# A change to a kernel

A Trainium2 kernel in Tile. Each change is traced through the code before it is run; then its result is given, and at the end why.

## The inputs

From the reference program:

~~~python
D_MODEL = 1024
BATCH = 1
SEQ = 512
DEPTH = 2
N_META = 16
CHUNK = 64
EPS = 1e-6
HG_HEADS = 4
HG_DIM = 128
HG_WIDTH = HG_HEADS * HG_DIM
RET_HEADS = 4
RET_DK = 32
RET_DV = 64
RET_QK_WIDTH = RET_HEADS * RET_DK
RET_V_WIDTH = RET_HEADS * RET_DV
ROPE_BASE = 10000.0
LRU_WIDTH = 256
LRU_BLOCKS = 4
LRU_BLOCK = LRU_WIDTH // LRU_BLOCKS
LRU_CONV = 4
LRU_C = 8.0
D_MIX = HG_WIDTH + RET_V_WIDTH + LRU_WIDTH
IN_SIZES = (HG_WIDTH, HG_WIDTH, HG_WIDTH, HG_WIDTH,
            RET_QK_WIDTH, RET_QK_WIDTH, RET_V_WIDTH, RET_V_WIDTH,
            LRU_WIDTH, LRU_WIDTH)
IN_COLS = sum(IN_SIZES)
IN_SPLITS = tuple(int(s) for s in np.cumsum(IN_SIZES)[:-1])
D_FF = 2816
FFN_CONV = 3
kernel_name = "hymba_hgrn2_retention_rglru_convffn"
_drawn_inputs = setup_inputs
def setup_inputs(seed: int = 0) -> dict:
    key = jax.random.key(seed)
    ks = jax.random.split(key, 24)
    f32 = jnp.float32
    def nrm(k, shape, scale):
        return scale * jax.random.normal(k, shape, f32)
    a_c = jax.random.uniform(ks[10], (DEPTH, LRU_WIDTH), f32, 0.9, 0.999)
    s = a_c ** (1.0 / LRU_C)
    return {
        "x": nrm(ks[0], (BATCH, SEQ, D_MODEL), 1.0),
        "meta_tokens": nrm(ks[1], (N_META, D_MODEL), 1.0),
        "norm_mix_g": 1.0 + nrm(ks[2], (DEPTH, D_MODEL), 0.02),
        "w_in": nrm(ks[3], (DEPTH, D_MODEL, IN_COLS), D_MODEL ** -0.5),
        "hg_lb_logits": nrm(ks[4], (DEPTH, HG_WIDTH), 0.1),
        "hg_norm_g": 1.0 + nrm(ks[5], (DEPTH, HG_DIM), 0.02),
        "ret_norm_g": 1.0 + nrm(ks[6], (DEPTH, RET_DV), 0.02),
        "lru_conv_w": nrm(ks[7], (DEPTH, LRU_CONV, LRU_WIDTH), LRU_CONV ** -0.5),
        "lru_conv_b": nrm(ks[8], (DEPTH, LRU_WIDTH), 0.01),
        "lru_gate_a_w": nrm(ks[9], (DEPTH, LRU_BLOCKS, LRU_BLOCK, LRU_BLOCK), LRU_BLOCK ** -0.5),
        "lru_gate_a_b": nrm(ks[11], (DEPTH, LRU_WIDTH), 0.01),
        "lru_gate_i_w": nrm(ks[12], (DEPTH, LRU_BLOCKS, LRU_BLOCK, LRU_BLOCK), LRU_BLOCK ** -0.5),
        "lru_gate_i_b": nrm(ks[13], (DEPTH, LRU_WIDTH), 0.01),
        "lru_lambda": jnp.log(s) - jnp.log1p(-s),
        "w_out": nrm(ks[14], (DEPTH, D_MIX, D_MODEL), D_MIX ** -0.5),
        "norm_ffn_g": 1.0 + nrm(ks[15], (DEPTH, D_MODEL), 0.02),
        "ffn_w_up": nrm(ks[16], (DEPTH, D_MODEL, 2 * D_FF), D_MODEL ** -0.5),
        "ffn_conv_w": nrm(ks[17], (DEPTH, FFN_CONV, 2 * D_FF), FFN_CONV ** -0.5),
        "ffn_conv_b": nrm(ks[18], (DEPTH, 2 * D_FF), 0.01),
        "ffn_w_down": nrm(ks[19], (DEPTH, D_FF, D_MODEL), D_FF ** -0.5),
        "final_norm_g": 1.0 + nrm(ks[20], (D_MODEL,), 0.02),
    }
def setup_inputs(seed=0):
    import zlib
    import numpy as np
    out = dict(_drawn_inputs(seed))
    spreads = {}
    factors = {'hg_lb_logits': 8.0,
     'hg_norm_g': 4.603,
     'ret_norm_g': 6.436,
     'lru_gate_a_b': 64.0,
     'lru_gate_i_b': 64.0,
     'norm_ffn_g': 2.734,
     'ffn_conv_b': 5.629,
     'final_norm_g': 8.699,
     'lru_conv_b': 5.655}
    for name, (base, spread) in spreads.items():
        noise = np.random.default_rng([zlib.crc32(name.encode()), seed]).standard_normal(out[name].shape)
        drawn = base * np.exp(spread * noise) if base else spread * noise
        out[name] = __import__('jax').numpy.asarray(drawn.astype(out[name].dtype))
    for name, factor in factors.items():
        out[name] = (out[name] * factor).astype(out[name].dtype)
    return out
~~~

## The kernel

This version passes the check below. Parts that the changes do not touch are left out, as marked.

~~~python
import math
from contextlib import ExitStack, nullcontext
import numpy as np
import concourse.bass as bass
import concourse.tile as tile
from concourse import mybir
from concourse._compat import with_exitstack
F32 = mybir.dt.float32
F32R = mybir.dt.float32r
I32 = mybir.dt.int32
AF = mybir.ActivationFunctionType
ALU = mybir.AluOpType
AX = mybir.AxisListType
PSUM = bass.MemoryType.PSUM
P = 128
D = 1024
KD = D // P
SEQ = 512
META = 16
T = SEQ + META
TP = 560
CH = 112
NCH = 5
DEPTH = 2
HH = 4
EPS = 1e-6
NIN = 26
NFF = 22
GROUPS = ((0, 7), (7, 14), (14, 22))
LRU_WAIT = 7.0
NORM_WAIT = 5.0
MAXH = 2
TB = 10
HP = {'h': 400, 'r': 400, 'n': 400, 'f': 400, 's': 400, 'w': 800}
RET_WAIT = 0.5
LEVEL_WAIT = 2.8
W_BT = 1.6
W_ST = 2.2
W_PV = 1.8
W_QX = 1.0
W_VC = 0.9
W_KT = 1.0
W_NH = 2.5
W_RN = 2.5
W_DIA = 0.8
W_VT = 0.5
H_WAIT = 1.5
B_WAIT = 4.0
FIRST = ('x04', 'x48', 'i', 'p', 'w', 'y08', 'w', 'w', 'k')
W_NB = 2.0
NWARM = 13
NWARM2 = 4
NWARM3 = 4
PRE0 = 0
CON_WAIT = 14.0
FIRST0 = 4
RW = CH + CH // 2
K_M1, K_M2, K_M4A, K_M4B, K_M8, K_M16A, K_M16B, NMK = 0, 56, 112, 168, 224, 280, 328, 376
HALVES = ((0, 264), (264, 264))
M_HQ, M_HF, M_HI, M_HG, M_RQ, M_RK, M_RV, M_RG, M_LX, M_LY = 0, 4, 8, 12, 16, 17, 18, 20, 22, 24
C_GMIX, C_GFFN, C_GFIN = 0, 8, 16
C_HGG, C_RETG = 24, 25
C_CW, C_CB, C_BA, C_BI = 26, 34, 36, 38
C_FW = 40
C_FB = C_FW + 3 * 2 * NFF
NPAR = C_FB + 2 * NFF
C_LAM, C_LB = 0, 2 * DEPTH
NPRE = C_LB + 4 * DEPTH
K_ID, K_CEN, K_DIAG, K_CAUS, K_KVM, K_HEAD, K_G112 = 0, 128, 256, 368, 480, 736, 740
NKON = 742
@with_exitstack
def hybrid_trunk_kernel(ctx, tc, x, w_in, w_out, w_up, w_down, par, pre_in, lru_w, kon, msk, rope, out):
    nc = tc.nc
    V, S, G, PE = nc.vector, nc.scalar, nc.gpsimd, nc.tensor
    const = ctx.enter_context(tc.tile_pool(name="const", bufs=1))
    wpool = ctx.enter_context(tc.tile_pool(name="wpool", bufs=4))
    apool = ctx.enter_context(tc.tile_pool(name="apool", bufs=8))
    tpool = ctx.enter_context(tc.tile_pool(name="tpool", bufs=1))
    ps_mm = ctx.enter_context(tc.tile_pool(name="ps_mm", bufs=4, space=PSUM))
    ps_mx = ctx.enter_context(tc.tile_pool(name="ps_mx", bufs=4, space=PSUM))
    uid = [0]
    def nm(s):
        uid[0] += 1
        return f"{s}_{uid[0]}"
    def big(tag="t", bufs=TB, shape=(P, TP), dt=F32):
        return tpool.tile(list(shape), dt, tag=tag, name=nm(tag), bufs=bufs)
    def half(tag="hs", bufs=4):
        return tpool.tile([P, 264], F32, tag=tag, name=nm(tag), bufs=bufs)
    clk = [0.0]
    live = []
    queued = []
    done = set()
    def mm(o, a, b, start=True, stop=True):
        PE.matmul(o, a, b, start=start, stop=stop)
        n = 1
        for d in b.shape[1:]:
            n *= d
        clk[0] += (n / 2400 + 0.003) if b.dtype == F32R else (4 * max(n, 64) / 2400 + 0.006)
    def tr(o, a, n=P):
        PE.transpose(o, a, ident[0:n, 0:n])
        clk[0] += 0.22
    def launch(key, gen, wait):
        queued.append([gen, clk[0] + wait, key])
    def tick():
        heads = sum(1 for m in live if m[2][0] == "h")
        for m in list(queued):
            if m[2][0] == "h":
                if heads >= MAXH:
                    continue
                heads += 1
            queued.remove(m)
            live.append(m)
        for m in list(live):
            if clk[0] >= m[1]:
                try:
                    with tc.high_priority(HP[m[2][0]]) if HP.get(m[2][0]) else nullcontext():
                        d = next(m[0])
                    m[1] = d + clk[0]
                except StopIteration:
                    live.remove(m)
                    done.add(m[2])
    def finish(key):
        while key not in done:
            clk[0] += 0.3
            tick()
    def mx():
        return ps_mx.tile([P, 512], F32, tag="mx", name=nm("mx"))
    hT = const.tile([P, KD, T], F32, tag="hT", name="hT")
    xh = const.tile([P, KD, T], F32R, tag="xh", name="xh")
    xl = const.tile([P, KD, T], F32R, tag="xl", name="xl")
    kc = const.tile([P, NKON], F32, tag="kc", name="kc")
    mk = const.tile([P, NMK], I32, tag="mk", name="mk")
    pr = [const.tile([P, NPAR], F32, tag=f"pr{l}", name=f"pr{l}") for l in range(DEPTH)]
    gw = [const.tile([P, 4, P], F32, tag=f"gw{l}", name=f"gw{l}") for l in range(DEPTH)]
    pre = const.tile([P, NPRE], F32, tag="pre", name="pre")
    mean0 = const.tile([P, 1], F32, tag="mean0", name="mean0")
    ones = const.tile([P, P], F32, tag="ones", name="ones")
    eps = const.tile([P, 1], F32, tag="eps", name="eps")
    one = const.tile([P, 1], F32, tag="one", name="one")
    neg = const.tile([P, 1], F32, tag="neg", name="neg")
    lbt = const.tile([P, 3, HH], F32, tag="lbt", name="lbt")
    lru_c = [const.tile([P, 2], F32, tag=f"lc{l}", name=f"lc{l}") for l in range(DEPTH)]
# ... lines 143 to 150 left out
    def hgrn_in(h):
        return [M_HF + h, M_HQ + h, M_HI + h]
    order_in = ([M_LX] + hgrn_in(0) + [M_LX + 1] + hgrn_in(1) + [M_RK, M_RQ, M_RV, M_RV + 1]
                + hgrn_in(2) + [M_LY, M_LY + 1] + hgrn_in(3) + [M_HG, M_RG, M_RG + 1, M_HG + 1, M_HG + 2, M_HG + 3])
    for l in range(DEPTH):
        for m in order_in:
            units.append((w_in[l, m], KD))
        for m in range(KD):
            units.append((w_out[l, m], KD))
        for g, (k0, k1) in enumerate(GROUPS):
            ups = [(w_up[l, c], KD) for j in range(k0, k1) for c in (j, NFF + j)]
            dns = [(w_down[l, m, :, a:b, :], b - a) for (a, b) in (GROUPS[g],) for m in range(KD)]
            if g > 0:
                prev = units[-KD:]
                del units[-KD:]
                units += ups[:2] + prev + ups[2:] + dns
            else:
                units += ups + dns
    raws, ready = {}, {}
    n_raw, n_prep, n_pop = [0], [0], [0]
    def fetch(upto):
        while n_raw[0] <= min(upto, len(units) - 1):
            i = n_raw[0]
            src, kn = units[i]
            r = wpool.tile([P, KD * P], F32, tag="raw", name=nm("raw"), bufs=3)
            nc.sync.dma_start(r[:, 0:kn * P].rearrange("p (k c) -> p k c", c=P), src)
            raws[i] = (r, kn)
            n_raw[0] += 1
    def prep(upto):
        while n_prep[0] <= min(upto, len(units) - 1):
            i = n_prep[0]
            fetch(i)
            r, kn = raws.pop(i)
            wh = wpool.tile([P, KD * P], F32R, tag="wh", name=nm("wh"))
            wl = wpool.tile([P, KD * P], F32R, tag="wl", name=nm("wl"))
            n = kn * P
            S.copy(wh[:, 0:n], r[:, 0:n])
            V.tensor_tensor(wl[:, 0:n], r[:, 0:n], wh[:, 0:n].bitcast(F32), op=ALU.subtract)
            ready[i] = (wh, wl)
            n_prep[0] += 1
            fetch(i + 2)
    def pop():
        i = n_pop[0]
        n_pop[0] += 1
        prep(i + 3)
        return ready.pop(i)
    def product(w, xs, t0, n, ks, ps, first, last):
        wh, wl = w
        for a, k in enumerate(ks):
            hi, lo = xs[k]
            c = slice(k * P, (k + 1) * P)
            mm(ps[:, 0:n], wh[:, c], hi[:, t0:t0 + n], start=(first and a == 0), stop=False)
            mm(ps[:, 0:n], wh[:, c], lo[:, t0:t0 + n], start=False, stop=False)
            mm(ps[:, 0:n], wl[:, c], hi[:, t0:t0 + n], start=False, stop=(last and a == len(ks) - 1))
            if a % 2 == 1:
                tick()
    def run_units(todo, xs, halves, ks=None, first=0, last=0, between=None, late=0):
        n = len(todo)
        ks = list(range(len(xs))) if ks is None else ks
        blocks = []
        i = 0
        while i < n:
            if i == 0 and first:
                b = min(first, n)
            elif last and i == n - last:
                b = last
            else:
                b = 1
            blocks.append(range(i, i + b))
            i += b
        for blk in blocks:
            ws = {}
            for hi_, (t0, cn) in enumerate(halves):
                split_k = late if (late and blk[0] == 0 and hi_ == 0) else 0
                held = {}
                for u in blk:
                    if u not in ws:
                        ws[u] = pop()
                    if len(todo[u]) > 3:
                        t0, cn = todo[u][3][hi_]
                    ps = ps_mm.tile([P, 512], F32, tag="mm", name=nm("mm"))
                    if split_k:
                        held[u] = ps
                        product(ws[u], xs, t0, cn, ks[:-split_k], ps, True, False)
                        continue
                    product(ws[u], xs, t0, cn, ks, ps, True, True)
                    if todo[u][0] is not None:
                        finish(todo[u][0])
                    todo[u][1](hi_, t0, cn, ps)
                for u in held:
                    product(ws[u], xs, t0, cn, ks[-split_k:], held[u], False, True)
                    todo[u][1](hi_, t0, cn, held[u])
                if len(blk) > 1 and between is not None:
                    between(blk, hi_)
            for u in blk:
                if todo[u][2] is not None:
                    todo[u][2]()
    def split(src, hi, lo):
        S.copy(hi, src)
        V.tensor_tensor(lo, src, hi.bitcast(F32), op=ALU.subtract)
    accs = {}
    def norm_sq(k, t0, n):
        if k in (0, KD - 1):
            a = half("acc", 2) if k == 0 else half("hs")
            accs.setdefault(t0, []).append(a)
            S.activation(a[:, 0:n], hT[:, k, t0:t0 + n], AF.Square)
            return
        a = accs[t0][0]
        sq = half("hs")
        S.activation(sq[:, 0:n], hT[:, k, t0:t0 + n], AF.Square)
        V.tensor_tensor(a[:, 0:n], a[:, 0:n], sq[:, 0:n], op=ALU.add)
    def rstd(terms, n):
        m = 2 if n <= 2 * P else 3
        w = n // m
        ps = mx()
        for a, t in enumerate(terms):
            for i in range(m):
                mm(ps[0:w, 8 * i + a:8 * i + a + 1], t[:, i * w:(i + 1) * w], mean0[:, 0:1])
        ss, sd, rs = (big("sm", 9, (P, 20)) for _ in range(3))
        V.tensor_reduce(ss[0:w, 0:m], ps[0:w, 0:8 * m].rearrange("p (i a) -> p i a", a=8)[:, :, 0:len(terms)],
                        axis=AX.X, op=ALU.add)
        S.activation(sd[0:w, 0:m], ss[0:w, 0:m], AF.Sqrt, bias=eps[0:w], scale=1.0)
        V.reciprocal(rs[0:w, 0:m], sd[0:w, 0:m])
        dg = half("dg", 2)
        V.tensor_tensor(dg[0:w, 0:n].rearrange("p (i t) -> p i t", t=w), ident[0:w, 0:w].unsqueeze(1).to_broadcast([w, m, w]),
                        rs[0:w, 0:m].unsqueeze(2).to_broadcast([w, m, w]), op=ALU.mult)
        return dg, w
    def spread(dgw, n):
        dg, w = dgw
        ps = mx()
        mm(ps[:, 0:n], ones[0:w, :], dg[0:w, 0:n])
        return ps[:, 0:n]
    def norm_rest(t0, n, emit):
        d = rstd(accs.pop(t0), n)
        yield W_NB
        rs = spread(d, n)
        for k in range(KD):
            emit(k, rs)
    def norm_emit(l, col, t0, n, k, rs):
        y = half("hs")
        V.scalar_tensor_tensor(y[:, 0:n], hT[:, k, t0:t0 + n], pr[l][:, col + k:col + k + 1], rs,
                               op0=ALU.mult, op1=ALU.mult)
        split(y[:, 0:n], xh[:, k, t0:t0 + n], xl[:, k, t0:t0 + n])
    def norm_split(l, col, t0, n):
        yield from norm_rest(t0, n, lambda k, rs: norm_emit(l, col, t0, n, k, rs))
    def norm_later(key, f, *a):
        launch(key, f(*a), NORM_WAIT if key[2] and key[0] == 'n' else 1.3)
    xs_norm = [(xh[:, k], xl[:, k]) for k in range(KD)]
    def pieces(t0, n):
        o, e = t0, t0 + n
        while o < e:
            c, q = divmod(o, CH)
            if q == 0 and e - o >= CH:
                k = (e - o) // CH
                yield c, k, 0, CH, o - t0
                o += k * CH
            else:
                m = min(CH - q, e - o)
                yield c, 1, q, m, o - t0
                o += m
    def hgrn_tiles(q0):
        d = {k: big() for k in ("P", "B", "A", "vT")}
        d["Q"] = big("rr", 3, (P, NCH, RW))
        G.memset(d["P"][:, T:TP], 1.0)
        G.memset(d["Q"][:, NCH - 1, T - (NCH - 1) * CH:CH], 0.0)
        if q0:
            G.memset(d["Q"][:, 0, 0:q0], 0.0)
        for k in ("B", "vT"):
            G.memset(d[k][:, T:TP], 0.0)
        return d
    def hgrn_evac(l, h, d):
        def f(i, t0, n, ps):
            S.activation(d["P"][:, t0:t0 + n], ps[:, 0:n], AF.Sigmoid)
            S.activation(d["B"][:, t0:t0 + n], ps[:, 0:n], AF.Sigmoid, scale=-1.0)
            if l > 0:
                S.activation(d["P"][:, t0:t0 + n], d["P"][:, t0:t0 + n], AF.Identity,
                             bias=lbt[:, 0, h:h + 1], scale=lbt[:, 1, h:h + 1])
        def q(i, t0, n, ps):
            sg = half("hs")
            S.activation(sg[:, 0:n], ps[:, 0:n], AF.Sigmoid)
            sc = lbt[:, 2, h:h + 1] if l > 0 else float(P ** -0.5)
            for c, k, o, m, at in pieces(t0, n):
                V.scalar_tensor_tensor(
                    d["Q"][:, c:c + k, o:o + m],
                    sg[:, at:at + k * m].rearrange("p (c t) -> p c t", t=m), sc,
                    ps[:, at:at + k * m].rearrange("p (c t) -> p c t", t=m), op0=ALU.mult, op1=ALU.mult)
        def v(i, t0, n, ps):
            S.copy(d["vT"][:, t0:t0 + n], ps[:, 0:n])
        return f, q, v
    def hgrn(l, h, d, on):
# ... lines 341 to 351 left out
        def mul(o, a, b):
            V.tensor_tensor(o, a, b, op=ALU.mult)
        def blocks(x, n, hb, which):
            return (x[:, :, 0:2 * n * hb].rearrange("p c (n two h) -> p c n two h", two=2, h=hb)[:, :, :, which, :])
        def decays(t, n, which):
            return t[:, :, 0:2 * n].rearrange("p c (n two) -> p c n two", two=2)[:, :, :, which]
        def grow(x, n, hb, t, which):
            o = blocks(x, n, hb, which)
            mul(o, o, decays(t, n, 1 - which).unsqueeze(3).to_broadcast([P, NCH, n, hb]))
        def scores(w):
            pp = (mx(), mx())
            for c in range(NCH):
                mm(pp[c // 3][0:CH, (c % 3) * w:(c % 3 + 1) * w], B[:, c * CH:(c + 1) * CH], rr[:, c, 0:w])
            return [(slice(0, 3), 3, pp[0][0:CH, 0:3 * w].rearrange("p (c w) -> p c w", w=w)),
                    (slice(3, 5), 2, pp[1][0:CH, 0:2 * w].rearrange("p (c w) -> p c w", w=w))]
        def put(cs, k, src, n, hb, m):
            o = blocks(sc[:, cs, :], n, hb, 1)
            V.copy_predicated(o, mk[0:CH, m:m + n * hb].rearrange("p (n h) -> p n h", h=hb).unsqueeze(1)
                              .to_broadcast([CH, k, n, hb]), src.rearrange("p c (n h) -> p c n h", h=hb))
        mul(a3, rr[:, :, 0:CH], p3)
        S.copy(rr[:, :, CH:RW].unsqueeze(3), blocks(a3, 56, 1, 1))
        yield W_DIA
        ss = scores(RW)
# ... lines 375 to 380 left out
        rr = big("rr", 3, (P, NCH, RW))
        S.copy(rr[:, :, 0:56].rearrange("p c (n h) -> p c n h", h=2), blocks(a3, 28, 2, 1))
        grow(a3, 28, 2, t2, 1)
        mul(t4, decays(t2, 28, 0), decays(t2, 28, 1))
        S.copy(rr[:, :, 112:168].rearrange("p c (n h) -> p c n h", h=4), blocks(a3, 14, 4, 1))
        mul(rr[:, :, 56:112].rearrange("p c (n h) -> p c n h", h=4), blocks(a3, 14, 4, 1),
            t2.rearrange("p c (n f) -> p c n f", f=4)[:, :, :, 1].unsqueeze(3).to_broadcast([P, NCH, 14, 4]))
        yield W_VT
        for c in range(NCH):
# ... lines 390 to 392 left out
            if c == 3:
                S.copy(vc[:, 0:4, :], pv[0:CH, :].rearrange("p (c e) -> p c e", e=P))
            if c == 4:
                S.copy(vc[:, 4, :], pv[0:CH, 0:P])
        yield LEVEL_WAIT
        ss = scores(168)
# ... lines 399 to 421 left out
        for cs, k, s_ in ss:
            put(cs, k, s_[:, :, 0:56], 7, 8, K_M8)
            put(cs, k, s_[:, :, 56:104], 3, 16, K_M16A)
            put(cs, k, s_[:, :, 104:152], 3, 16, K_M16B)
        def part(x, lo, hi, t, i):
            mul(x[:, :, lo:hi], x[:, :, lo:hi], t[:, :, i:i + 1].to_broadcast([P, NCH, hi - lo]))
        rr = big("rr", 3, (P, NCH, RW))
# ... lines 429 to 461 left out
        ss, sd, rs = (big("sm", 9, (P, 20))[0:CH] for _ in range(3))
        for o, sq, c0, k in parts:
# ... lines 464 to 472 left out
        for o, sq, c0, k in parts:
# ... lines 474 to 476 left out
        for _, sq, c0, k in parts:
# ... lines 478 to 482 left out
    def ret_evac(dst):
        def f(i, t0, n, ps):
            S.copy(dst[:, t0:t0 + n], ps[:, 0:n])
        return f
    swap = [(i + 16) % 32 for i in range(32)]
    def retention(l, kr, qr, vT, on):
# ... lines 489 to 519 left out
        R = None
        for c in range(NCH):
# ... lines 522 to 541 left out
            if c < NCH - 1:
# ... lines 543 to 549 left out
                R = Rn
# ... lines 551 to 557 left out
        sd, rs = (big("sm", 9, (P, 20))[0:CH] for _ in range(2))
        S.activation(sd, ss, AF.Sqrt, bias=eps[0:CH], scale=1.0 / 64)
        V.reciprocal(rs, sd)
        for i in range(3):
            g = 8 if i < 2 else 4
            o = osb[i][0:CH, 0:g * 64].rearrange("p (g e) -> p g e", e=64)
            V.tensor_tensor(o, o, rs[:, 8 * i:8 * i + g].unsqueeze(2).to_broadcast([CH, g, 64]), op=ALU.mult)
        yield W_RN
        for i in range(3):
            k = 2 if i < 2 else 1
            o = mx()
            for pair in range(2):
# ... lines 570 to 573 left out
            for pair in range(2):
                S.activation(on[pair][:, 2 * i * CH:2 * i * CH + n], o[:, pair * k * CH:pair * k * CH + n], AF.Copy,
                             scale=pr[l][:, C_RETG:C_RETG + 1])
    def lru_prep(l):
        lam = pre[:, C_LAM + 2 * l:C_LAM + 2 * l + 2]
        tt = const.tile([P, 5, 2], F32, tag=f"lp{l}", name=f"lp{l}")
        ng, w, z, z2, s = (tt[:, i, :] for i in range(5))
        V.tensor_scalar(ng, lam, -1.0, None, op0=ALU.mult)
        V.tensor_tensor(w, lam, ng, op=ALU.min)
        S.activation(w, w, AF.Exp)
        V.tensor_scalar(z, w, 2.0, None, op0=ALU.add)
        V.reciprocal(z, z)
        V.tensor_tensor(z, z, w, op=ALU.mult)
        V.tensor_tensor(z2, z, z, op=ALU.mult)
        V.tensor_scalar(s, z2, 1.0 / 17, 1.0 / 15, op0=ALU.mult, op1=ALU.add)
        for c in (13, 11, 9, 7, 5, 3, 1):
            V.tensor_tensor(s, s, z2, op=ALU.mult)
            V.tensor_scalar(s, s, 1.0 / c, None, op0=ALU.add)
        V.tensor_tensor(s, s, z, op=ALU.mult)
        V.tensor_scalar(ng, ng, 0.0, None, op0=ALU.max)
        V.scalar_tensor_tensor(s, s, 2.0, ng, op0=ALU.mult, op1=ALU.add)
        V.tensor_scalar(lru_c[l], s, 4.0, None, op0=ALU.mult)
    def lb_prep():
        a0, a1 = pre[:, C_LB:C_LB + 4], pre[:, C_LB + 4:C_LB + 8]
        tt = const.tile([P, 4, 4], F32, tag="lbp", name="lbp")
        m, e0, e1, r = (tt[:, i, :] for i in range(4))
        V.tensor_tensor(m, a0, a1, op=ALU.max)
        V.tensor_tensor(e0, a0, m, op=ALU.subtract)
        V.tensor_tensor(e1, a1, m, op=ALU.subtract)
        S.activation(e0, e0, AF.Exp)
        S.activation(e1, e1, AF.Exp)
        V.tensor_tensor(r, e0, e1, op=ALU.add)
        V.reciprocal(r, r)
        V.tensor_tensor(e0, e0, r, op=ALU.mult)
        V.tensor_tensor(e1, e1, r, op=ALU.mult)
        V.tensor_tensor(e1, e0, e1, op=ALU.add)
        V.tensor_tensor(lbt[:, 0, :], e1, e0, op=ALU.subtract)
        V.tensor_scalar(lbt[:, 1, :], lbt[:, 0, :], -1.0, 1.0, op0=ALU.mult, op1=ALU.add)
        V.tensor_scalar(lbt[:, 2, :], lbt[:, 1, :], float(P ** -0.5), None, op0=ALU.mult)
    def lru_evac(dst):
        def f(i, t0, n, ps):
            S.copy(dst[:, 3 + t0:3 + t0 + n], ps[:, 0:n])
        return f
    def lru(l, j, xp, on):
        p = pr[l]
        xc = big()
        cw = C_CW + 4 * j
        S.activation(xc[:, 0:T], xp[:, 3:3 + T], AF.Identity, bias=p[:, C_CB + j:C_CB + j + 1],
                     scale=p[:, cw + 3:cw + 4])
        for i in (2, 1, 0):
            V.scalar_tensor_tensor(xc[:, 0:T], xp[:, i:i + T], p[:, cw + i:cw + i + 1], xc[:, 0:T],
                                   op0=ALU.mult, op1=ALU.add)
        r, ig = big(), big()
        yield LRU_WAIT
        for (t0, n) in HALVES:
            for (dst, wi, bc) in ((r, 0, C_BA), (ig, 1, C_BI)):
                ps = mx()
                mm(ps[:, 0:n], gw[l][:, 2 * wi + j, :], xc[:, t0:t0 + n])
                S.activation(dst[:, t0:t0 + n], ps[:, 0:n], AF.Sigmoid, bias=p[:, bc + j:bc + j + 1], scale=1.0)
            yield 0.5
        th, rd = big(), big()
        S.activation(th[:, 0:T], r[:, 0:T], AF.Tanh, scale=lru_c[l][:, j:j + 1])
        V.tensor_tensor(ig[:, 0:T], ig[:, 0:T], xc[:, 0:T], op=ALU.mult)
        S.activation(r[:, 0:T], th[:, 0:T], AF.Identity, bias=one, scale=1.0)
        for (t0, n) in HALVES:
            V.reciprocal(rd[:, t0:t0 + n], r[:, t0:t0 + n])
        S.activation(th[:, 0:T], th[:, 0:T], AF.Sqrt)
        V.scalar_tensor_tensor(th[:, 0:T], th[:, 0:T], 2.0, rd[:, 0:T], op0=ALU.mult, op1=ALU.mult)
        V.tensor_tensor(th[:, 0:T], th[:, 0:T], ig[:, 0:T], op=ALU.mult)
        S.activation(rd[:, 0:T], rd[:, 0:T], AF.Identity, bias=neg, scale=2.0)
        V.tensor_tensor_scan(on[:, 0:T], rd[:, 0:T], th[:, 0:T], 0.0, op0=ALU.mult, op1=ALU.add)
    def silu_gate(on, hi, lo):
        def f(i, t0, n, ps):
            sg = half("hs")
            S.activation(sg[:, 0:n], ps[:, 0:n], AF.Sigmoid)
            V.tensor_tensor(sg[:, 0:n], sg[:, 0:n], ps[:, 0:n], op=ALU.mult)
            V.tensor_tensor(sg[:, 0:n], sg[:, 0:n], on[:, t0:t0 + n], op=ALU.mult)
            split(sg[:, 0:n], hi[:, t0:t0 + n], lo[:, t0:t0 + n])
        return f
    def gelu_gate(on, hi, lo):
        def f(i, t0, n, ps):
            y, q = half("hs"), half("hs")
            S.activation(q[:, 0:n], ps[:, 0:n], AF.Square, scale=math.sqrt(0.044715))
            V.scalar_tensor_tensor(y[:, 0:n], q[:, 0:n], 1.0, ps[:, 0:n], op0=ALU.add, op1=ALU.mult)
            S.activation(y[:, 0:n], y[:, 0:n], AF.Sigmoid, scale=2.0 * math.sqrt(2.0 / math.pi))
            V.tensor_tensor(y[:, 0:n], y[:, 0:n], ps[:, 0:n], op=ALU.mult)
            V.tensor_tensor(y[:, 0:n], y[:, 0:n], on[:, t0:t0 + n], op=ALU.mult)
            split(y[:, 0:n], hi[:, t0:t0 + n], lo[:, t0:t0 + n])
        return f
    def resid(m):
        def f(i, t0, n, ps):
            V.tensor_tensor(hT[:, m, t0:t0 + n], hT[:, m, t0:t0 + n], ps[:, 0:n], op=ALU.add)
        return f
    def layer(l):
        lastl = l == DEPTH - 1
        mg = [None] * KD
        plan = {}
        ons = [None] * KD
        def get_on(k):
            if ons[k] is None:
                ons[k] = big("on", 4, (P, T))
            return ons[k]
        def gate_evac(kind, k):
            def f(i, t0, n, ps):
                if mg[k] is None:
                    mg[k] = (apool.tile([P, T], F32R, tag="ah", name=nm("ah")),
                             apool.tile([P, T], F32R, tag="al", name=nm("al")))
                kind(get_on(k), *mg[k])(i, t0, n, ps)
            return f
        for h in range(HH):
            box = {}
            def lazy(j, h=h, box=box):
                def f(i, t0, n, ps):
                    if not box:
                        box["d"] = hgrn_tiles(14 if lastl else 0)
                        box["f"] = hgrn_evac(l, h, box["d"])
                    box["f"][j](i, t0, n, ps)
                return f
            def fin(h=h, box=box):
                def g():
                    yield from hgrn(l, h, box["d"], get_on(h))
                launch(("h", l, h), g(), H_WAIT)
            for j in range(3):
                plan[(M_HF, M_HQ, M_HI)[j] + h] = (None, lazy(j), fin if j == 2 else None)
            plan[M_HG + h] = (("h", l, h), gate_evac(silu_gate, h), None)
        rb = {}
        def keep(key, pad=0, z=0):
            def f(i, t0, n, ps):
                if key not in rb:
                    rb[key] = big()
                    if pad:
                        G.memset(rb[key][:, 0:pad], 0.0)
                    if z:
                        G.memset(rb[key][:, 0:z], 0.0)
                S.copy(rb[key][:, pad + t0:pad + t0 + n], ps[:, 0:n])
            return f
        def rfin():
            def g():
                yield 0.0
                yield from retention(l, rb["k"], rb["q"], [rb["v0"], rb["v1"]], [get_on(4), get_on(5)])
            launch(("r", l), g(), RET_WAIT)
        def lfin(j):
            def g():
                yield from lru(l, j, rb[f"x{j}"], get_on(6 + j))
            launch(("l", l, j), g(), 0.6)
        plan[M_RK], plan[M_RQ] = (None, keep("k"), None), (None, keep("q", z=14 if lastl else 0), None)
        plan[M_RV], plan[M_RV + 1] = (None, keep("v0"), None), (None, keep("v1"), rfin)
        for j in range(2):
            plan[M_LX + j] = (None, keep(f"x{j}", 3), lambda j=j: lfin(j))
            plan[M_RG + j] = (("r", l), gate_evac(silu_gate, 4 + j), None)
            plan[M_LY + j] = (("l", l, j), gate_evac(gelu_gate, 6 + j), None)
        hv = ((14, 258), (272, 256)) if lastl else HALVES
        for m in (M_RQ, M_RG, M_RG + 1, M_LY, M_LY + 1, *range(M_HQ + 1, M_HQ + HH), *range(M_HG, M_HG + HH)):
            plan[m] = (*plan[m], hv)
        run_units([plan[m] for m in order_in], xs_norm, HALVES, first=FIRST0 if l == 0 else 4)
        def resid_sq(m):
            def f(i, t0, n, ps):
                V.tensor_tensor(hT[:, m, t0:t0 + n], hT[:, m, t0:t0 + n], ps[:, 0:n], op=ALU.add)
                norm_sq(m, t0, n)
            return f
        def norm_next(blk, hi_):
            if KD - 1 in blk:
                norm_later(("n", l, hi_), norm_split, l, C_GFFN, *hv[hi_])
        run_units([(None, resid_sq(m), None) for m in range(KD)], mg, hv, ks=[0, 1, 2, 6, 7, 4, 5, 3],
                  first=4, last=4, between=norm_next)
        c0 = META if lastl else 0
        cn = T - c0
        hd = ((META, 256), (272, 256)) if lastl else HALVES
        act = {}
        def up_pair(j):
            us = {}
            def ev(key, m):
                w = C_FW + 3 * m
                def f(i, t0, n, ps):
                    if key not in us:
                        us[key] = (big(), big())
                        if c0 == 0:
                            G.memset(us[key][0][:, 0:2], 0.0)
                    u, c = us[key]
                    S.copy(u[:, 2 + t0:2 + t0 + n], ps[:, 0:n])
                    o = max(t0, c0)
                    S.activation(c[:, o - c0:t0 + n - c0], ps[:, o - t0:n], AF.Identity,
                                 bias=pr[l][:, C_FB + m:C_FB + m + 1], scale=pr[l][:, w + 2:w + 3])
                return f
            def conv(key, m):
                u, c = us[key]
                w = C_FW + 3 * m
                for i in (1, 0):
                    V.scalar_tensor_tensor(c[:, 0:cn], u[:, i + c0:i + c0 + cn], pr[l][:, w + i:w + i + 1],
                                           c[:, 0:cn], op0=ALU.mult, op1=ALU.add)
                return c
            def g_done():
                c = us["cg"] = conv("g", j)
                sg = big()
                S.activation(sg[:, 0:cn], c[:, 0:cn], AF.Sigmoid)
                V.tensor_tensor(c[:, 0:cn], c[:, 0:cn], sg[:, 0:cn], op=ALU.mult)
            def v_done():
                cv = conv("v", NFF + j)
                V.tensor_tensor(cv[:, 0:cn], cv[:, 0:cn], us["cg"][:, 0:cn], op=ALU.mult)
                ah = apool.tile([P, T], F32R, tag="ah", name=nm("ah"))
                al = apool.tile([P, T], F32R, tag="al", name=nm("al"))
                split(cv[:, 0:cn], ah[:, c0:T], al[:, c0:T])
                act[j] = (ah, al)
            return [(None, ev("g", j), g_done), (None, ev("v", NFF + j), v_done)]
        def down(g, evac, **kw):
            k0, k1 = GROUPS[g]
            run_units([(None, evac(m), None) for m in range(KD)], [act[k] for k in range(k0, k1)], hd, **kw)
        for g, (k0, k1) in enumerate(GROUPS):
            ups = [up_pair(j) for j in range(k0, k1)]
            if g == 0:
                run_units([u for p_ in ups for u in p_], xs_norm, hv, first=4)
            else:
                run_units(ups[0], xs_norm, hv)
                down(g - 1, resid)
                run_units([u for p_ in ups[1:] for u in p_], xs_norm, hv)
        def final(t0, n):
            ys = {}
            def emit(k, rs):
                if k % 2 == 0:
                    ys[0] = big("t", TB, (P, 2, 256))
                y = ys[0]
                V.scalar_tensor_tensor(y[:, k % 2, 0:n], hT[:, k, t0:t0 + n], pr[l][:, C_GFIN + k:C_GFIN + k + 1],
                                       rs, op0=ALU.mult, op1=ALU.mult)
                if k % 2 == 1:
                    nc.sync.dma_start(out[(k - 1) * P:(k + 1) * P, t0 - META:t0 - META + n]
                                      .rearrange("(j p) t -> p j t", p=P), y[:, :, 0:n])
            yield from norm_rest(t0, n, emit)
        def norm_after(blk, hi_):
            if KD - 1 not in blk:
                return
            if lastl:
                norm_later(("f", l, hi_), final, *hd[hi_])
            else:
                norm_later(("n", l + 1, hi_), norm_split, l + 1, C_GMIX, *hd[hi_])
        down(len(GROUPS) - 1, resid_sq, first=4, late=1, last=4, between=norm_after)
        if lastl:
            finish(("f", l, 1))
    with tc.manual_schedule(engines={mybir.EngineType.PE, mybir.EngineType.SP}):
        V.memset(eps, EPS)
        V.memset(one, 1.0)
        G.memset(mean0, 1.0 / D)
        G.memset(ones, 1.0)
        S.activation(neg, one, AF.Sqrt)
        V.memset(neg, -1.0)
        (a0, an), (b0, bn) = HALVES
        for w in FIRST:
            if w[0] == "x":
                k0, k1 = int(w[1]), int(w[2])
                nc.sync.dma_start(hT[:, k0:k1, a0:a0 + an], x[:, k0:k1, a0:a0 + an])
            elif w[0] == "y":
                k0, k1 = int(w[1]), int(w[2])
                nc.sync.dma_start(hT[:, k0:k1, b0:b0 + bn], x[:, k0:k1, b0:b0 + bn])
            elif w == "p":
                nc.sync.dma_start(pr[0], par[0])
            elif w == "w":
                fetch(n_raw[0])
            elif w == "i":
                nc.sync.dma_start(kc[:, 0:P], kon[:, 0:P])
            else:
                nc.sync.dma_start(kc[:, P:], kon[:, P:])
        ps = mx()
        def warm(n):
            for _ in range(n):
                PE.matmul(ps[:, 0:P], ones, ones, start=True, stop=True)
        warm(NWARM)
        with tc.high_priority(HP['w']) if HP['w'] else nullcontext():
            prep(PRE0)
        with tc.high_priority(HP['s']) if HP['s'] else nullcontext():
            terms = []
            for k in range(0, KD, 2):
                sq, tq = half("acc", 2), half("hs")
                S.activation(sq[:, 0:an], hT[:, k, a0:a0 + an], AF.Square)
                V.tensor_tensor(tq[:, 0:an], hT[:, k + 1, a0:a0 + an], hT[:, k + 1, a0:a0 + an], op=ALU.mult)
                V.tensor_tensor(tq[:, 0:an], tq[:, 0:an], sq[:, 0:an], op=ALU.add)
                terms.append(tq)
            d = rstd(terms, an)
            warm(NWARM2)
            rs = spread(d, an)
            warm(NWARM3)
            for k in range(KD):
                norm_emit(0, C_GMIX, a0, an, k, rs)
        def second_half():
            for k in range(KD):
                norm_sq(k, b0, bn)
            yield B_WAIT
            yield from norm_split(0, C_GMIX, b0, bn)
        def rest():
            yield CON_WAIT
            nc.sync.dma_start(gw[0], lru_w[0])
            nc.sync.dma_start(pre, pre_in)
            nc.sync.dma_start(mk, msk)
            for l in range(DEPTH):
                lru_prep(l)
            lb_prep()
            yield 60.0
            nc.sync.dma_start(gw[1], lru_w[1])
            nc.sync.dma_start(pr[1], par[1])
        launch(("n", 0, 1), second_half(), 0.0)
        launch(("c",), rest(), 0.0)
        for l in range(DEPTH):
            layer(l)
def _tables():
    kon = np.zeros((P, NKON), np.float64)
    kon[:, K_ID:K_ID + P] = np.eye(P)
    bd = np.kron(np.eye(2), np.ones((64, 64))) / 64
    kon[:, K_CEN:K_CEN + P] = np.eye(P) - bd
    kon[:CH, K_DIAG:K_DIAG + CH] = np.eye(CH)
    s, t = np.meshgrid(np.arange(CH), np.arange(CH), indexing="ij")
    kon[:CH, K_CAUS:K_CAUS + CH] = s <= t
    lg = np.log1p(-np.exp2(-5.0 - np.arange(4)))
    hd = np.arange(P) // 32
    g112 = np.exp(lg * CH)
    kon[:, K_KVM:K_KVM + 256] = (hd[:, None] == (np.arange(256) // 64)[None, :]) * g112[hd][:, None]
    kon[:, K_HEAD:K_HEAD + 4] = hd[:, None] == np.arange(4)[None, :]
    kon[:, K_G112] = g112[hd]
    msk = np.zeros((P, NMK), np.int32)
    t1, si = np.arange(CH), np.arange(CH)[:, None]
    def later(h, n):
        return t1[:2 * n * h][(t1[:2 * n * h] // h) % 2 == 1][None, :]
    for at, h, n in ((K_M1, 1, 56), (K_M2, 2, 28), (K_M8, 8, 7)):
        t = later(h, n)
# ... lines 895 to 910 left out
def _layout(a):
    f = {k: np.asarray(v) for k, v in a.items()}
    x = np.concatenate([f["meta_tokens"], f["x"][0]], axis=0)
    o = {"x": x.T.reshape(KD, P, T).transpose(1, 0, 2)}
    def tiles(w):
        l, k, m = w.shape
        return w.reshape(l, k // P, P, m // P, P).transpose(0, 3, 2, 1, 4)
# ... lines 918 to 921 left out
    def col(v):
        return v.reshape(-1, P).T
# ... lines 924 to 926 left out
    for l in range(DEPTH):
        p = par[l]
        p[:, C_GMIX:C_GMIX + 8] = col(f["norm_mix_g"][l])
        p[:, C_GFFN:C_GFFN + 8] = col(f["norm_ffn_g"][l])
        p[:, C_GFIN:C_GFIN + 8] = col(f["final_norm_g"])
# ... lines 932 to 942 left out
        p[:, C_FB:C_FB + 2 * NFF] = col(f["ffn_conv_b"][l])
        for wi, key in enumerate(("lru_gate_a_w", "lru_gate_i_w")):
            for b in range(4):
                q = (b % 2) * 64
# ... lines 947 to 950 left out
_INS = ["x", "w_in", "w_out", "w_up", "w_down", "par", "pre", "lru_w", "kon", "msk", "rope"]
def kernel(**inputs):
# ... lines 953 to 957 left out
    for name in _INS:
        a = np.ascontiguousarray(laid[name])
        arrays[f"in_{name}_dram"] = a
        args.append(nc.dram_tensor(f"in_{name}_dram", a.shape, mybir.dt.from_np(a.dtype), kind="ExternalInput").ap())
    args.append(nc.dram_tensor("out_0_dram", (D, SEQ), F32, kind="ExternalOutput").ap())
    with tile.TileContext(nc) as tc:
        hybrid_trunk_kernel(tc, *args)
    r = _run(nc, [arrays], core_ids=[0])
# ... lines 966 to 968 left out
~~~

## The check

Each version is built for the chip and then run in the instruction-level simulator with its race detector on. The run must end, and the outputs must be finite and agree with the reference within bounds. A version can fail by a data race, a semaphore race, a deadlock, NaN or inf, wrong values, a read of memory that it has not written, or a refusal by the build. The simulator fills memory that was never written with NaN and refuses most reads of bytes that still belong to an earlier tile. Tile gives a tile its slot at its first write; tiles of one tag take their slots in the order in which the code first writes them, while other ready work may be reordered; a deadlock over slots is found when the kernel is built.

## Change 1, to the kernel above

~~~diff
--- before.py
+++ after.py
@@ -46,7 +46,7 @@
 W_VT = 0.5
 H_WAIT = 1.5
 B_WAIT = 4.0
-FIRST = ('x04', 'x48', 'i', 'p', 'w', 'y08', 'w', 'w', 'k')
+FIRST = ('x04', 'x48', 'w', 'i', 'p', 'w', 'y08', 'w', 'k')
 W_NB = 2.0
 NWARM = 13
 NWARM2 = 4
@@ -54,6 +54,7 @@
 PRE0 = 0
 CON_WAIT = 14.0
 FIRST0 = 4
+JOINT = 2
 RW = CH + CH // 2
 K_M1, K_M2, K_M4A, K_M4B, K_M8, K_M16A, K_M16B, NMK = 0, 56, 112, 168, 224, 280, 328, 376
 HALVES = ((0, 264), (264, 264))
@@ -204,7 +205,7 @@
             mm(ps[:, 0:n], wl[:, c], hi[:, t0:t0 + n], start=False, stop=(last and a == len(ks) - 1))
             if a % 2 == 1:
                 tick()
-    def run_units(todo, xs, halves, ks=None, first=0, last=0, between=None, late=0):
+    def run_units(todo, xs, halves, ks=None, first=0, last=0, between=None, late=0, joint=0):
         n = len(todo)
         ks = list(range(len(xs))) if ks is None else ks
         blocks = []
@@ -223,7 +224,19 @@
             for hi_, (t0, cn) in enumerate(halves):
                 split_k = late if (late and blk[0] == 0 and hi_ == 0) else 0
                 held = {}
+                if joint and blk[0] == 0 and hi_ == 0:
+                    for u in blk[:joint]:
+                        ws[u] = pop()
+                        held[u] = ps_mm.tile([P, 512], F32, tag="mm", name=nm("mm"))
+                    for a, k in enumerate(ks):
+                        for u in held:
+                            product(ws[u], xs, t0, cn, [k], held[u], a == 0, a == len(ks) - 1)
+                        tick()
+                    for u in held:
+                        todo[u][1](hi_, t0, cn, held[u])
                 for u in blk:
+                    if u in held:
+                        continue
                     if u not in ws:
                         ws[u] = pop()
                     if len(todo[u]) > 3:
@@ -237,7 +250,7 @@
                     if todo[u][0] is not None:
                         finish(todo[u][0])
                     todo[u][1](hi_, t0, cn, ps)
-                for u in held:
+                for u in held if split_k else ():
                     product(ws[u], xs, t0, cn, ks[-split_k:], held[u], False, True)
                     todo[u][1](hi_, t0, cn, held[u])
                 if len(blk) > 1 and between is not None:
@@ -725,7 +738,7 @@
         hv = ((14, 258), (272, 256)) if lastl else HALVES
         for m in (M_RQ, M_RG, M_RG + 1, M_LY, M_LY + 1, *range(M_HQ + 1, M_HQ + HH), *range(M_HG, M_HG + HH)):
             plan[m] = (*plan[m], hv)
-        run_units([plan[m] for m in order_in], xs_norm, HALVES, first=FIRST0 if l == 0 else 4)
+        run_units([plan[m] for m in order_in], xs_norm, HALVES, first=FIRST0 if l == 0 else 4, joint=0 if l else JOINT)
         def resid_sq(m):
             def f(i, t0, n, ps):
                 V.tensor_tensor(hT[:, m, t0:t0 + n], hT[:, m, t0:t0 + n], ps[:, 0:n], op=ALU.add)
@@ -836,25 +849,79 @@
             for _ in range(n):
                 PE.matmul(ps[:, 0:P], ones, ones, start=True, stop=True)
         warm(NWARM)
-        with tc.high_priority(HP['w']) if HP['w'] else nullcontext():
-            prep(PRE0)
-        with tc.high_priority(HP['s']) if HP['s'] else nullcontext():
+        ws = []
+        def cut(i):
+            fetch(i)
+            r, kn = raws.pop(i)
+            wh = wpool.tile([P, KD * P], F32R, tag="wh", name=nm("wh"))
+            wl = wpool.tile([P, KD * P], F32R, tag="wl", name=nm("wl"))
+            ready[i] = (wh, wl)
+            n_prep[0] = i + 1
+            ws.append((r, wh, wl))
+        def hi(i, *hs):
+            r, wh, wl = ws[i]
+            for a in hs:
+                S.copy(wh[:, a[0] * P:a[1] * P], r[:, a[0] * P:a[1] * P])
+        def lo(i, *hs):
+            r, wh, wl = ws[i]
+            for a in hs:
+                V.tensor_tensor(wl[:, a[0] * P:a[1] * P], r[:, a[0] * P:a[1] * P],
+                                wh[:, a[0] * P:a[1] * P].bitcast(F32), op=ALU.subtract)
+        def sq_s(k):
+            t = half("acc", 2)
+            S.activation(t[:, 0:an], hT[:, k, a0:a0 + an], AF.Square)
+            return t
+        def sq_v(k):
+            t = half("hs")
+            V.tensor_tensor(t[:, 0:an], hT[:, k, a0:a0 + an], hT[:, k, a0:a0 + an], op=ALU.mult)
+            return t
+        def add(a, b):
+            V.tensor_tensor(a[:, 0:an], a[:, 0:an], b[:, 0:an], op=ALU.add)
+        ya, ys = {}, {}
+        def scale(k):
+            ya[k] = half("hs")
+            V.scalar_tensor_tensor(ya[k][:, 0:an], hT[:, k, a0:a0 + an], pr[0][:, C_GMIX + k:C_GMIX + k + 1], rs,
+                                   op0=ALU.mult, op1=ALU.mult)
+            S.copy(xh[:, k, a0:a0 + an], ya[k][:, 0:an])
+        def rem(k):
+            V.tensor_tensor(xl[:, k, a0:a0 + an], ya[k][:, 0:an], xh[:, k, a0:a0 + an].bitcast(F32), op=ALU.subtract)
+        with tc.manual_schedule(engines={mybir.EngineType.Activation, mybir.EngineType.DVE}):
             terms = []
-            for k in range(0, KD, 2):
-                sq, tq = half("acc", 2), half("hs")
-                S.activation(sq[:, 0:an], hT[:, k, a0:a0 + an], AF.Square)
-                V.tensor_tensor(tq[:, 0:an], hT[:, k + 1, a0:a0 + an], hT[:, k + 1, a0:a0 + an], op=ALU.mult)
-                V.tensor_tensor(tq[:, 0:an], tq[:, 0:an], sq[:, 0:an], op=ALU.add)
-                terms.append(tq)
+            for k in (0, 4):
+                s0, v0 = sq_s(k), sq_v(k + 1)
+                s1, v1 = sq_s(k + 2), sq_v(k + 3)
+                add(v0, s0)
+                add(v1, s1)
+                terms += [v0, v1]
+            H0, H1 = (0, 4), (4, 8)
+            for i in range(4):
+                cut(i)
+            hi(0, (0, 8))
+            lo(0, (0, 8))
+            hi(1, H0)
             d = rstd(terms, an)
+            hi(1, H1)
+            lo(1, H0)
             warm(NWARM2)
             rs = spread(d, an)
             warm(NWARM3)
-            for k in range(KD):
-                norm_emit(0, C_GMIX, a0, an, k, rs)
-        def second_half():
+            scale(0)
+            scale(1)
+            rem(0)
+            lo(1, H1)
+            for k in range(2, KD):
+                scale(k)
+                rem(k - 1)
+                if k == 3:
+                    hi(2, (0, 8))
+            rem(KD - 1)
+            hi(3, (0, 8))
+            lo(2, (0, 8))
             for k in range(KD):
                 norm_sq(k, b0, bn)
+                if k == 1:
+                    lo(3, (0, 8))
+        def second_half():
             yield B_WAIT
             yield from norm_split(0, C_GMIX, b0, bn)
         def rest():
~~~

### Trace

1. The diff, hunk by hunk.
 - `FIRST`: the first weight fetch moves ahead of `'i'` and `'p'` (SP queue, tag `raw`).
 - `JOINT = 2` is a new constant.
 - `run_units` gains `joint` and a block that pops two units, takes two `mm` PSUM tiles and interleaves their k steps.
 - `for u in held if split_k else ()` restricts the late loop.
 - `layer` passes `joint` for layer 0 only.
 - The prologue replaces `prep(PRE0)` and the norm loop by `cut`, `hi`, `lo`, `sq_s`, `sq_v`, `scale` and `rem`, under a nested `manual_schedule` for Activation and DVE (tags `raw`, `wh`, `wl`, `acc`, `hs`).
 - The eight second-half `norm_sq` calls move out of `second_half` into that block.

2. `FIRST` still holds three `'w'`, so units 0, 1 and 2 go to raw slots 0, 1 and 2. `ident` comes by `'i'`, `pr[0]` by `'p'` and the second half of hT by `'y08'`. Each is issued before any traced reader, and Tile waits on the DMA itself. Nothing is lost.

3. Does `cut(3)` block? `fetch(3)` takes a fourth `raw` tile with `bufs=3`, so its DMA waits for raw 0 to be released, which needs `hi(0)` and `lo(0)`, both traced later. `hi(0)` needs raw 0's DMA, already issued, and a fresh `wh` slot; `lo(0)` needs `hi(0)`. Neither needs an SP instruction behind raw 3, because x, `i`, `p`, `y08` and `k` all precede it.
 Could program order spanning several manual engines make this a build deadlock? The old code already had an SP fetch ahead of PE work it depends on: raw 7 needs raw 4 free, hence the copy into wh 4, hence wh 0 free, hence unit 0's second-half matmuls, traced later on PE. Both engines were manual there, so order is kept per engine. No cycle is formed.

4. Counters after the cuts: `n_raw` = 4, `n_prep` = 4, `ready` holds 0 to 3. The first `pop` calls `prep(3)`, which does nothing. The second calls `prep(4)`: fetch(4), copy, subtract, fetch(6). Raw 4, 5 and 6 need raw 1, 2 and 3 released, and `hi`/`lo` 1 to 3 read them inside the manual block. Does every column get written? `hi(1)` and `lo(1)` cover (0,4) and (4,8); units 0, 2 and 3 use (0,8). All 1024 columns of `wh` and `wl` are covered. wh 4 waits for wh 0 until unit 0's second half, and ACT and DVE are no longer held to order for that copy.

5. `acc` (2 slots) and `hs` (4 slots) in the terms loop. First trip: squares 0 and 2 fill both `acc` slots, v(1) and v(3) take hs 0 and 1, then both adds. Second trip: square 4 reuses acc 0 after `add(v0, s0)`, an earlier DVE instruction with no wait on square 4. hs 2 and 3 hold the last two sums. All eight k are counted once: (0,1), (2,3), (4,5), (6,7).

6. ACT in order: four squares, hi(0), hi(1,H0), Sqrt, hi(1,H1), copies. DVE: products and adds, lo(0), reduce, reciprocal, diagonal, lo(1,H0), scale(0), scale(1), rem(0), lo(1,H1), and so on. Sqrt waits for the reduce; the reduce waits for lo(0) and PE; lo(0) waits for hi(0), which is before Sqrt. lo(1,H0) follows the reciprocal and needs only hi(1,H0). scale(0) needs `rs` from `spread` on PE, which needs the diagonal, earlier on DVE. `eps` is memset before the block. The waits form no loop.

7. `hs` afterwards: ya 0 to 3 take hs 4 to 7, freed by the rstd matmuls. scale(4) takes hs 8 in ya 0's slot, whose readers are its own copy and rem(0), both already traced. Middle trip k=5: scale(5) needs ya 1 free, and rem(1) ran at k=2. Last: rem(7) after the loop.
 `norm_sq(1)` takes hs 12 in ya 4's slot, released by rem(4). `norm_sq(5)` takes hs 16 in hs 12's slot; its reader is the add of k=1, behind lo(2), which needs hi(2), issued on ACT at k=3. lo(3) follows that add and needs hi(3), placed on ACT before the first `norm_sq`. hi(3) waits for raw 3, settled in step 3. The k=7 square stays in hs 18 and the accumulator in acc, as `norm_split` expects; three `hs` slots remain for rotation.

8. Values in `scale` and `rem`: the copy rounds into F32R `xh`, and `rem` subtracts `xh` bitcast to F32 from the same `ya`, the same arithmetic as `norm_emit` with `split`. The multiply has one PSUM input (`rs`) beside SBUF hT; the Trainium skill's PSUM page allows VectorE at most one PSUM tensor input, so the operand is legal.

9. Joint accumulation: `blk[:2]` is units 0 and 1, with separate banks. `product` with `[k]` has inner a = 0, so start is true only at outer a = 0 and stop only at outer a = 7. k=0 starts once, k=4 adds three matmuls, k=7 stops on the last. Does one group's start clear the other's bits? The Trainium skill's PSUM page limits the clear to the bank written; each tile is [P,512] F32, one full bank, so the groups are separate. The rstd and spread tiles entered by `tick()` use `mx` banks.

10. Skipped parts of the normal path: units 0 and 1 are M_LX and M_HF, with no finish key and no own halves; `todo[u][1]` evacuates them in the same order. `u in held` skips them in half 0; `held` is fresh in half 1. In the late path, u enters `held` only on its own trip, so it is not skipped, and the final loop still runs.

11. Is half 1 of `xh` written in the trace before its matmuls? No `finish` guards it; the clock does. Each unit's product costs about 24 × 0.113 = 2.7 µs. The first joint tick comes near 0.7 after the launch and returns 4.0, so rstd is issued near 4.8 and spread plus emits near 7, during unit 2. Half 1 begins near 10.8. The order holds with margin. `rest` fires near 15 as before; the LRU gates come after the block, near 21.6.

12. Names: `hi`, `lo`, `ws` and `ys` at kernel scope are locals or parameters in the printed helpers. Parts of hgrn, retention, kernel, _layout and _tables are left out, so a free use of those names there is not judged. Nesting `manual_schedule` is builder behaviour that the printed lines do not settle.

13. Forecast: no fault was found. The riskiest access is raw 3's DMA into raw 0's slot while ACT and DVE are held in order; it is closed by `hi(0, (0, 8))` and `lo(0, (0, 8))`, which depend on nothing behind it. Half 1 of `xh` is closed by the clock count. The version is expected to pass.

Verdict before the run: it passes the check (chance of passing: 87 in 100).

### Result

The version passed the check.

## Why change 1 passed

A near version read memory that it had not written, or went out of bounds:

~~~text
RuntimeError: Attempt to read data for sbuf tensor xh_74 (id: 7) accessed memory that's uninitialized
~~~

From that version to this one:

~~~diff
--- before.py
+++ after.py
@@ -232,4 +232,5 @@
                         for u in held:
                             product(ws[u], xs, t0, cn, [k], held[u], a == 0, a == len(ks) - 1)
+                        tick()
                     for u in held:
                         todo[u][1](hi_, t0, cn, held[u])
~~~

The easiest break is the second half of `xh`. Nothing but the trace order puts its writes before block 0's half-1 matmuls: the generator `second_half` must be resumed by `tick()` three times first.

`product` with `[k]` has only `a` = 0, so `if a % 2 == 1` never ticks in the joint block; the added `tick()` does. Counted from the launch, each tick comes after six matmuls of 0.113, or 0.678. The first tick yields `B_WAIT`, due 4.678; the tick at 4.746 traces `rstd`, whose 6 matmuls (two terms in `accs`, three pieces each) add 0.676, so the rest is due at 7.422. The tick at 7.456, in the third unit, traces `spread` and the emits. Half 1 starts near 11.97.

Without that line the first tick is at 6.102, `rstd` at 10.170 and the emits due at 12.846, while half 1 starts at 11.524. Its first matmuls are then traced before any write of `xh[:, k, 264:528]`, so no dependency on those later writes can protect them. That fits the message's uninitialized read of `xh_74`; the exact columns are likely, not named. The rule comes from the code and the message.

On a chip. No chip run of this version is shown, and a pass in the simulator leaves that open.

The trace in hindsight. Step 11 decided it: it found that only the clock guards half 1 and used the joint tick. Its later times leave out that `rstd` and `spread` advance `clk` through `mm`. "spread plus emits near 7" is somewhat early: 4.746 + 0.676 + 2.0 is due at 7.422 and runs at 7.456, still in the third unit. "Half 1 begins near 10.8" is false: four units give 10.848, plus 0.676 and 0.446, near 11.97. The block's end near 21.6 likewise becomes about 22.8. The order survives. Step 13 ranked raw 3's slot as riskiest; the near run broke at `xh` instead. The pass settles the doubts over the nested `manual_schedule` and the helper names for this build.

To carry over. When a change splits a matmul loop whose ticks also trace a producer, count the ticks and clock that remain, including matmuls inside the resumed generator, and check that the producer's writes are still traced before the first reader.
